# A change to a kernel

A Trainium2 kernel in Tile for eight cores. Each change is traced through the code before it is run; then its result is given, and at the end why.

## The inputs

From the reference program:

~~~python
D_MODEL = 2048
BATCH = 1
SEQ = 256
DEPTH = 1
RET_HEADS = 8
RET_DK = 128
RET_DV = 256
RET_CHUNK = 128
POOL_WINDOWS = (2, 4, 8, 16)
POOL_GROUPS = len(POOL_WINDOWS)
POOL_DIM = 1024
POOL_GDIM = POOL_DIM // POOL_GROUPS
N_BRANCH = 2
PEER_HEADS = 8
PEER_NKEYS = 128
PEER_N_EXPERTS = PEER_NKEYS * PEER_NKEYS
PEER_DKEY = 256
PEER_DHALF = PEER_DKEY // 2
PEER_TOPK = 16
PEER_BLOCK = 128
ROPE_BASE = 10000.0
EPS = 1e-6
Q_DIM = RET_HEADS * RET_DK
V_DIM = RET_HEADS * RET_DV
SPLITS = (Q_DIM, Q_DIM, V_DIM, V_DIM, POOL_DIM, N_BRANCH * D_MODEL)
IN_COLS = sum(SPLITS)
kernel_name = "hybrid_retention_pool_peer_block"
_drawn_inputs = setup_float32
def setup_float32(seed: int = 0) -> dict:
    key = jax.random.key(0)
    ks = jax.random.split(key, 16)
    f32 = jnp.float32
    nrm = lambda k, shape, scale: jax.random.normal(k, shape, f32) * scale
    return {
        "x": nrm(ks[0], (BATCH, SEQ, D_MODEL), 1.0),
        "norm1_w": 1.0 + nrm(ks[1], (DEPTH, D_MODEL), 0.02),
        "w_in": nrm(ks[2], (DEPTH, D_MODEL, IN_COLS), D_MODEL ** -0.5),
        "w_ret_o": nrm(ks[3], (DEPTH, V_DIM, D_MODEL), V_DIM ** -0.5),
        "w_pool_lin": nrm(ks[4], (DEPTH, POOL_GROUPS, POOL_GDIM, POOL_GDIM), POOL_GDIM ** -0.5),
        "pool_scale": 1.0 + nrm(ks[5], (DEPTH, POOL_DIM), 0.1),
        "w_pool_o": nrm(ks[6], (DEPTH, POOL_DIM, D_MODEL), POOL_DIM ** -0.5),
        "w_out": nrm(ks[7], (DEPTH, D_MODEL, D_MODEL), D_MODEL ** -0.5),
        "norm2_w": 1.0 + nrm(ks[8], (DEPTH, D_MODEL), 0.02),
        "peer_w_q": nrm(ks[9], (DEPTH, D_MODEL, PEER_HEADS * PEER_DKEY), D_MODEL ** -0.5),
        "peer_sub_keys": nrm(ks[10], (DEPTH, 2, PEER_NKEYS, PEER_DHALF), PEER_DHALF ** -0.5),
        "peer_u": nrm(ks[11], (DEPTH, PEER_N_EXPERTS, D_MODEL), D_MODEL ** -0.5),
        "peer_v": nrm(ks[12], (DEPTH, PEER_N_EXPERTS, D_MODEL), 0.5),
        "final_norm_w": 1.0 + nrm(ks[13], (D_MODEL,), 0.02),
    }
def setup_float32(seed=0):
    import zlib
    import numpy as np
    out = dict(_drawn_inputs(seed))
    spreads = {}
    factors = {}
    for name, (base, spread) in spreads.items():
        noise = np.random.default_rng([zlib.crc32(name.encode()), seed]).standard_normal(out[name].shape)
        drawn = base * np.exp(spread * noise) if base else spread * noise
        out[name] = __import__('jax').numpy.asarray(drawn.astype(out[name].dtype))
    for name, factor in factors.items():
        out[name] = (out[name] * factor).astype(out[name].dtype)
    return out
def setup_inputs():
    return {k: jnp.asarray(v).astype(jnp.bfloat16) for k, v in setup_float32(0).items()}
~~~

## The kernel

This version passes the check below. Parts that the changes do not touch are left out, as marked.

~~~python
import numpy as np
import ml_dtypes
from concourse import mybir
import concourse.bass as bass
from concourse.libnrt import PhysicalAddress, get_dma_mask_from_physical
bf = mybir.dt.bfloat16
f32 = mybir.dt.float32
u32 = mybir.dt.uint32
ACTF = mybir.ActivationFunctionType
OP = mybir.AluOpType
AX = mybir.AxisListType
R8 = ("core_a", "core_b", "hbm")
EPS = 1e-6
ENG = mybir.EngineType
NS4 = 24
def input_shard_spec():
    return {
        "w_ret_o": (None, None, R8),
        "w_pool_lin": (None, ("core_a", "core_b"), None, None),
        "pool_scale": (None, ("core_a", "core_b")),
        "w_pool_o": (None, None, R8),
        "w_out": (None, None, R8),
# ... lines 23 to 28 left out
def _tables():
# ... lines 30 to 35 left out
    for tt in range(2):
# ... lines 37 to 40 left out
    iota128 = np.tile(np.arange(128, dtype=np.float32), (128, 1))
# ... lines 42 to 66 left out
def kernel(tc, ins, outs):
    nc = tc.nc
    SP, ACT, V, PL, PE = nc.sync, nc.scalar, nc.vector, nc.gpsimd, nc.tensor
# ... lines 70 to 79 left out
    parp = pidp % 2
    parl = PL.partition_id() % 2
    x, w_in = ins["x"], ins["w_in"]
    with tc.sbuf_pool(name="sb", bufs=1) as sb, tc.psum_pool(name="ps", bufs=1) as ps:
        def T(shape, dt, name, tag=None, bufs=None):
            kw = {}
            if bufs is not None:
                kw["bufs"] = bufs
            return sb.tile(shape, dt, name=name, tag=tag or name, **kw)
        def PB(name):
            return ps.tile([128, 512], f32, name=name, tag="big", bufs=6)
        def PTR(name):
            return ps.tile([128, 1024], bf, name=name, tag="tr", bufs=2)
        DEP = mybir.DependencyInfo(mybir.DependencyClass.Sync, mybir.DependencyReason.DATA)
        chain = []
        gate = []
        def bulk(insts, depth):
            names = list(gate)
            del gate[:]
            if len(chain) >= depth:
                names += chain[-depth]
            for b in insts:
                for n in names:
                    tc.add_manual_dep(b.ins, n, DEP, reason="load order")
            chain.append([i.ins.name for i in insts])
        def hold(inst):
            gate.append(inst.ins.name)
        sbc = T([128, 256], bf, "sbc")
        xn = T([128, 2, 2048], bf, "xn", "s8", 4)
        xv = x[0].rearrange("(a p) d -> p a d", p=128)
        def load_x(eng, lo, hi):
            eng.dma_start(out=xn[:, :, lo:hi], in_=xv[:, :, lo:hi])
        load_x(SP, 0, 512)
        vst = T([16, 128], bf, "vst")
# ... lines 114 to 117 left out
        onesb = T([128, 128], bf, "onesb")
        PL.memset(onesb[:], 1.0)
        PL.affine_select(sbc[:, 0:128], onesb[:], [[1, 128]], OP.is_equal, 0.0, base=0, channel_multiplier=-1)
        PL.affine_select(sbc[:, 128:256], onesb[:], [[1, 128]], OP.is_ge, 0.0, base=0, channel_multiplier=-1)
        def W4(name):
            return T([128, 4, 512], bf, name, "s4", NS4)
        def ldw(dst, off, width, kq, nk):
            src = w_in[0, kq * 128:(kq + nk) * 128, bass.ds(off, width)]
            return SP.dma_start(out=dst, in_=src.rearrange("(k p) c -> p k c", p=128))
# ... lines 127 to 137 left out
        SP.dma_start(out=sfc[:], in_=d_sf.ap())
        cfc = T([128, 20], f32, "cfc")
        SP.dma_start(out=cfc[:], in_=d_cf.ap()[bass.ds(pid, 1)].rearrange("o p f -> p (o f)"))
        cbc = T([128, 544], bf, "cbc")
        n2b = T([128, 2], bf, "n2b")
        wP = T([128, 8, 256], bf, "wP", "s4", NS4)
        for kq in (0, 4):
            bulk([SP.dma_start(out=wP[:, kq:kq + 4, :], in_=w_in[0, bass.ds(par * 1024 + kq * 128, 512), bass.ds(pgrp * 256 + 6144, 256)].rearrange("(k p) c -> p k c", p=128))], 5)
        wlin = T([128, 2, 256], bf, "wlin")
        def ldhalves(name, off, depth):
            r = []
            for h in range(2):
                t = T([128, 8, 256], bf, f"{name}{h}", "s4", NS4)
                for q in (0, 4):
                    bulk([ldw(t[:, q:q + 4, :], off, 256, 8 * h + q, 4)], depth)
                r.append(t)
            return r
        wG = ldhalves("wG", pid * 256 + 4096, 5)
        SP.dma_start(out=cbc[:, 0:384], in_=d_cb.ap()[bass.ds(pid, 1), :, 0:384].rearrange("o p f -> p (o f)"))
        SP.dma_start(out=wlin[:], in_=ins["w_pool_lin"][0, 0].rearrange("(k p) c -> p k c", p=128))
        wCR = ldhalves("wCR", pid * 256 + 7168, 5)
        wCP = ldhalves("wCP", pid * 256 + 9216, 5)
        xo = T([128, 2, 256], bf, "xo")
        skn = T([128, 2, 128], bf, "skn")
        SP.dma_start(out=n2b[:], in_=ins["norm2_w"][0].rearrange("(p j) -> p j", j=2))
        def ldw8(name, key, hs=(0, 1)):
            r = []
            for h in hs:
                t = T([128, 8, 256], bf, f"{name}{h}", "s4", NS4)
                bulk([SP.dma_start(out=t[:], in_=ins[key][0, h * 1024:(h + 1) * 1024].rearrange("(k p) c -> p k c", p=128))], 3)
                r.append(t)
            return r
        wf = T([128, 256], bf, "wf")
        ur = []
        uspare = []
        def load_u(lo, hi):
            if not uspare:
                uspare.append(T([128, 4, 512], bf, "uspare", "s4", NS4))
            for i in range(lo, hi):
                t = T([128, 4, 512], bf, f"ur{i}", "s4", NS4)
                uv_ = ins["peer_u"][0, i * 128:(i + 1) * 128, :].rearrange("(m j) (a d) -> a j m d", m=4, a=4)
                for a in range(4):
                    bulk([SP.dma_start(out=t[32 * a:32 * a + 32], in_=uv_[a])], 7)
                ur.append(t)
        vv = []
        def load_v(lo, hi):
            for i in range(lo, hi):
                t = T([128, 2048], bf, f"vv{i}", "s4", NS4)
                for h in range(2):
                    bulk([SP.dma_start(out=t[:, h * 1024:(h + 1) * 1024], in_=ins["peer_v"][0, i * 128:(i + 1) * 128, h * 1024:(h + 1) * 1024])], 4)
                vv.append(t)
        identb = sbc[:, 0:128]
        tri = sbc[:, 128:256]
        iota128 = cbc[:, 400:528]
        iota16 = cbc[:, 528:544]
        cosT = sfc[:, 0:128].rearrange("p (a f) -> p a f", a=2)
        sinT = sfc[:, 128:256].rearrange("p (a f) -> p a f", a=2)
        identf = T([128, 128], f32, "identf")
        warm = T([1, 2], f32, "warm")
        PL.memset(warm[:], 0.0)
        ACT.activation(warm[:, 1:2], warm[:, 0:1], ACTF.Gelu)
        onef = T([128, 1], f32, "onef")
        PL.memset(onef[:], 1.0)
        mhalf = T([128, 2], f32, "mhalf")
        PL.memset(mhalf[:], -0.5)
        poolr = T([128, 8, 256], bf, "poolr")
        retr = T([128, 8, 512], bf, "retr")
        mixr = T([128, 2, 8, 256], bf, "mixr")
        zr = T([128, 2, 8, 256], bf, "zr")
        z2r = T([128, 2, 8, 1], f32, "z2r")
        msgr = T([128, 2, 8, 48], bf, "msgr")
        sr = T([128, 2, 8, 6], f32, "sr")
        CH = ((0, 64), (64, 64), (128, 64), (192, 40), (232, 24))
        zs = retr[:].rearrange("p r (j t) -> p (r j) t", j=2)
        Gr = mixr
        xr = retr[:].rearrange("p r f -> p (r f)")
        xr0 = xr[:, 0:2048].rearrange("p (r f) -> p r f", r=8)
        xr1 = [xr[:, 2048:4096].rearrange("p (r c) -> p r c", r=8)[:, :, lo:lo + n] for lo, n in CH]
        yr0 = zr[:, 0]
        ya = mixr[:, 0].rearrange("p r f -> p (r f)")
        yb = zr[:, 1].rearrange("p r f -> p (r f)")
        yr2x = [(ya if lo < 192 else yb)[:, 10 * (lo % 192):10 * (lo % 192 + n)].rearrange("p (r f) -> p r f", r=10) for lo, n in CH]
        yr2 = [y[:, 0:8, :] for y in yr2x]
        qkT = T([128, 3, 256], bf, "qkT")
        prr = T([128, 256], bf, "prr")
        outsh = [qkT[:, 1, :], prr[:], poolr[:], retr[:], mixr[:], zr[:], z2r[:], msgr[:], sr[:]]
        order = tc.manual_schedule(engines={ENG.PE, ENG.DVE, ENG.Activation, ENG.SP, ENG.Pool})
        with order, tc.collective(replica_groups=G8, shared_outs=outsh, sems=26) as cc:
            S = cc.sems
            AG = "R p f -> S p R f"
            A2A = "R p S f -> S p R f"
            def send(dst, src, sem, **kw):
                return cc.remote_dma_broadcast_einops(dst, src, remote_sem=sem, **kw)
            def pair_send(dst, src_of, sem):
                for arm in tc.SwitchCoreId([ENG.Pool], n=128):
                    me, to = arm.pa.phys, arm.pa.phys ^ 1
                    pa = PhysicalAddress.from_phys(to)
                    cc.remote_dma(dst, src_of(arm.logical % 2), remote_sem=sem, pid=pa.pnc, routing_id=pa.rid,
                                  dma_engine_mask=get_dma_mask_from_physical(me, to))
                return 16
            def rstd_of(ss, name):
                r = T([128, ss.shape[1]], f32, name)
                PL.tensor_scalar(r[:], ss, 1.0 / 2048, EPS, OP.mult, OP.add)
                PL.tensor_tensor(r[:], r[:], mhalf[:, 0:ss.shape[1]], OP.pow)
                return r
            def row_diag(r, name, parts):
                hi = T([128, 256], bf, name + "h", "f1", 8)
                if parts == 1:
                    for tt in range(2):
                        V.tensor_scalar(hi[:, tt * 128:(tt + 1) * 128], identb, r[:, tt:tt + 1], None, OP.mult)
                    return [hi]
                df = T([128, 256], f32, name + "f", "f1", 8)
                lo = T([128, 256], bf, name + "l", "f1", 8)
                for tt in range(2):
                    V.tensor_scalar(df[:, tt * 128:(tt + 1) * 128], identb, r[:, tt:tt + 1], None, OP.mult)
                V.tensor_copy(hi[:], df[:])
                V.tensor_tensor(lo[:], df[:], hi[:], OP.subtract)
                return [hi, lo]
            def row_bcast(dg, o, name):
                pb = PB(name + "p")
                for n, d in enumerate(dg):
                    PE.matmul(pb[:, 0:256], lhsT=onesb[:], rhs=d[:], start=(n == 0), stop=(n == len(dg) - 1))
                ACT.copy(o[:], pb[:, 0:256])
            def adv(gen, n):
                for _ in range(n):
                    next(gen, None)
            wz = T([128, 512], bf, "wz", "f1", 8)
            V.memset(wz[:], 0.0)
            pw = PB("pw")
            def warmup(n):
                for _ in range(n):
                    PE.matmul(pw[:], lhsT=wz[:, 0:128], rhs=wz[:], start=True, stop=True)
            warmup(7)
            ACT.copy(identf[:], identb)
            pt = PTR("pt_v")
            PE.transpose(pt[:, 0:16], vst[:], identb[0:16, 0:16])
            w1T = T([128, 16], f32, "w1T")
            V.tensor_copy(w1T[:], pt[:, 0:16])
            vT = T([128, 2], f32, "vT")
            xT = T([128, 16, 256], bf, "xT", "s8", 4)
            pA = [PB(f"pA{tt}") for tt in range(2)]
            ss1 = T([128, 2], f32, "ss1")
            ss1c = T([128, 2, 4], f32, "ss1c")
            junk = T([128, 512], bf, "junk", "f1", 8)
            def xtrans(kb):
                ptv = PTR(f"pt_x{kb}")[:].rearrange("p (k t) -> p k t", k=4)
                ptw = ptv if kb else ps.tile([128, 1024], bf, name="pt_x0b", tag="big", bufs=6)[:].rearrange("p (k t) -> p k t", k=4)
                for k in range(4):
                    for tt in range(2):
                        kk = kb * 4 + k
                        PE.transpose((ptv if k < 2 else ptw)[:, k, tt * 128:(tt + 1) * 128], xn[:, tt, kk * 128:(kk + 1) * 128], identb)
                if kb:
                    V.tensor_tensor(xT[:, kb * 4:kb * 4 + 4, :], ptv, w1T[:, kb * 4:kb * 4 + 4].unsqueeze(2).to_broadcast([128, 4, 256]), OP.mult)
                else:
                    V.tensor_tensor(xT[:, 0:2, :], ptv[:, 0:2], w1T[:, 0:2].unsqueeze(2).to_broadcast([128, 2, 256]), OP.mult)
                    for k in range(2, 4):
                        ACT.activation(xT[:, k, :], ptw[:, k, :], ACTF.Copy, scale=w1T[:, k:k + 1])
                for tt in range(2):
                    ACT.activation(junk[:], xn[:, tt, kb * 512:kb * 512 + 512], ACTF.Square, accum_out=ss1c[:, tt, kb:kb + 1])
            def qkv(kb, lo=0, hi=4):
                for k in range(kb * 4 + lo, kb * 4 + hi):
                    for tt in range(2):
                        PE.matmul(pA[tt][:], lhsT=xT[:, k, tt * 128:(tt + 1) * 128], rhs=wA[k // 4][:, k % 4, :], start=(k == 0), stop=(k == 15))
            xtrans(0)
            xtrans(1)
            qkv(0)
            xtrans(2)
            qkv(1)
            xtrans(3)
            qkv(2)
            qkv(3)
            V.tensor_reduce(ss1[:], ss1c[:], AX.X, OP.add)
            ACT.copy(xo[:], xn[:, :, bass.ds(pida * 256, 256)])
            rs1 = rstd_of(ss1[:], "rs1")
            hs1 = T([128, 2], f32, "hs1")
            PL.tensor_scalar(hs1[:], rs1[:], 0.5, None, OP.mult)
            qs1 = T([128, 2, 2], f32, "qs1")
            V.tensor_tensor(qs1[:], cfc[:, 0:4].rearrange("p (q t) -> p q t", q=2), rs1[:].unsqueeze(1).to_broadcast([128, 2, 2]), OP.mult)
            RB1 = T([128, 256], f32, "RB1")
            csq = T([128, 2, 2, 2, 64], f32, "csq", "s8", 4)
            sfv = sfc[:].rearrange("p (c a f) -> p c a f", c=2, a=2)
            for tt in range(2):
                for h in range(2):
                    V.tensor_scalar(csq[:, tt, :, h, :], sfv[:, :, tt, :], qs1[:, h, tt:tt + 1], None, OP.mult)
            vn = []
            for tt in range(2):
                vt = T([128, 256], bf, f"vn{tt}")
                vn.append(vt)
            ro = []
            for tt in range(2):
                a_ = T([128, 2, 2, 64], f32, f"ra{tt}", "f1", 8)
                b_ = T([128, 2, 2, 64], f32, f"rb{tt}", "f1", 8)
                o_ = T([128, 2, 2, 64], bf, f"ro{tt}", "f1", 8)
                src = pA[tt][:, 0:256].rearrange("p (q h f) -> p q h f", q=2, h=2)
                V.tensor_tensor(a_[:], src, csq[:, tt, 0].unsqueeze(2).to_broadcast([128, 2, 2, 64]), OP.mult)
                V.tensor_tensor(b_[:], src, csq[:, tt, 1].unsqueeze(2).to_broadcast([128, 2, 2, 64]), OP.mult)
                V.tensor_tensor(o_[:, :, 0, :], a_[:, :, 0, :], b_[:, :, 1, :], OP.subtract)
                V.tensor_tensor(o_[:, :, 1, :], b_[:, :, 0, :], a_[:, :, 1, :], OP.add)
                ro.append(o_)
            for tt in range(2):
                ACT.activation(vn[tt][:], pA[tt][:, 256:512], ACTF.Copy, scale=rs1[:, tt:tt + 1])
            pPin = PB("pPin")
            for tt in range(2):
                for k in range(8):
                    PE.matmul(pPin[:, tt * 256:tt * 256 + 256], lhsT=xT[:, bass.ds(parp * 8 + k, 1), tt * 128:(tt + 1) * 128].rearrange("p o t -> p (o t)"), rhs=wP[:, k, :], start=(k == 0), stop=(k == 7))
            pinn = T([128, 2, 256], bf, "pinn", "f1", 8)
            for tt in range(2):
                ACT.activation(pinn[:, tt, :], pPin[:, tt * 256:tt * 256 + 256], ACTF.Copy, scale=rs1[:, tt:tt + 1])
            pB_ = [PB(f"pB{tt}") for tt in range(2)]
            for k in range(16):
                for tt in range(2):
                    PE.matmul(pB_[tt][:, 0:256], lhsT=xT[:, k, tt * 128:(tt + 1) * 128], rhs=wG[k // 8][:, k % 8, :], start=(k == 0), stop=(k == 15))
                if k == 1:
                    pt = PTR("pt_qk")
                    for tt in range(2):
                        for q in range(2):
                            PE.transpose(pt[:, q * 256 + tt * 128:q * 256 + tt * 128 + 128], ro[tt][:, q].rearrange("p h f -> p (h f)"), identb)
                    PE.transpose(pt[:, 512:514], vst2[:], identb[0:2, 0:2])
                    hold(V.tensor_copy(qkT[:, 0:3:2, :], pt[:, 0:512].rearrange("p (q t) -> p q t", q=2)))
                    V.tensor_copy(vT[:], pt[:, 512:514])
                    nq = pair_send(qkT[:, 1, :], lambda c: qkT[:, 2 - 2 * c, :], S[24])
                    cc.wait_inc(S[24], nq, acquire=[qkT[:, 1, :]])
                if k == 3:
                    dg1 = row_diag(rs1, "RB1", 2)
                if k == 13:
                    pb1 = ps.tile([128, 512], f32, name="pb1", tag="tr", bufs=2)
# ... lines 364 to 374 left out
                    V.tensor_tensor(pooled[:, :, 0:16], pPv[:, :, 0:16], cfc[:, 4:20].unsqueeze(1).to_broadcast([128, 2, 16]), OP.mult)
                if k == 9:
                    pL = pP
                    for h in range(2):
                        for j in range(2):
                            PE.matmul(pL[:, h * 256:h * 256 + 256], lhsT=wlin[:, j, h * 128:(h + 1) * 128], rhs=pooled[:, j, :], start=(j == 0), stop=(j == 1))
                    pls = T([128, 2, 256], bf, "pls", "f1", 8)
                    for h in range(2):
                        b = ACT.activation(pls[:, h], pL[:, h * 256:h * 256 + 256], ACTF.Copy, scale=vT[:, h:1 + h])
                        if h == 0:
                            hold(b)
                    np_ = pair_send(prr[:], lambda c: pls[:, 1 - c, :], S[25])
                    cc.wait_inc(S[25], np_, acquire=[prr[:]])
            wpo = T([128, 8, 256], bf, "wpo", "s4", NS4)
            bulk([SP.dma_start(out=wpo[:], in_=ins["w_pool_o"][0].rearrange("(k p) c -> p k c", p=128))], 3)
            wro = ldw8("wro", "w_ret_o", (0,))
            SP.dma_start(out=skn[:], in_=ins["peer_sub_keys"][0].rearrange("a (k s) d -> (a k) s d", s=2))
            pS = pPin
            def qk(of, lo, hi):
                return qkT[:, bass.ds(parp + of, 1), lo:hi].rearrange("p o t -> p (o t)")
            PE.matmul(pS[:, 0:256], lhsT=qk(1, 0, 128), rhs=qk(0, 0, 256), start=True, stop=True)
            PE.matmul(pS[:, 256:384], lhsT=qk(1, 128, 256), rhs=qk(0, 128, 256), start=True, stop=True)
            ps3 = pS[:, 0:384].rearrange("p (b t) -> p b t", b=3)
            sT = T([128, 384], bf, "sT", "f1", 8)
            sT3 = sT[:].rearrange("p (b t) -> p b t", b=3)
            ACT.copy(sT3[:, 1, :], ps3[:, 1, :])
            V.tensor_tensor(sT3[:, 0:3:2, :], ps3[:, 0:3:2, :], tri.unsqueeze(1).to_broadcast([128, 2, 128]), OP.mult)
            plsum = T([128, 256], bf, "plsum", "f1", 8)
            PL.tensor_tensor(plsum[:], pls[:, bass.ds(parl, 1), :].rearrange("p o t -> p (o t)"), prr[:], OP.add)
            n0 = send(poolr[:], plsum[:], S[0], repeat=AG)
            gsig = T([128, 2, 4, 128], f32, "gts", "s8", 4)
            pC = {}
            def gate_unit(part, tt, n):
                if tt == 0 and n == 0:
                    pC[part] = PB(f"pC{part}")
                wC = (wCR, wCP)[part]
                o = tt * 256 + n * 128
                for k in range(16):
                    PE.matmul(pC[part][:, o:o + 128], lhsT=wC[k // 8][:, k % 8, n * 128:(n + 1) * 128], rhs=xT[:, k, tt * 128:(tt + 1) * 128], start=(k == 0), stop=(k == 15))
            def gate_out(part):
                g = gsig[:, :, 2 * part:2 * part + 2, :]
                V.tensor_tensor(g, pC[part][:].rearrange("p (a n t) -> p a n t", a=2, n=2), RB1[:].rearrange("p (a t) -> p a t", a=2).unsqueeze(2).to_broadcast([128, 2, 2, 128]), OP.mult)
                ACT.activation(g, g, ACTF.Tanh, scale=0.5)
            gate_unit(0, 0, 0)
            pR = PB("pR")
            PE.matmul(pR[:, 0:256], lhsT=sT[:, 0:128], rhs=vn[0][:], start=True, stop=True)
            PE.matmul(pR[:, 256:512], lhsT=sT[:, 128:256], rhs=vn[0][:], start=True, stop=False)
            PE.matmul(pR[:, 256:512], lhsT=sT[:, 256:384], rhs=vn[1][:], start=False, stop=True)
            bst = T([128, 2, 6], f32, "bst")
            mv = T([128, 2, 2], f32, "mv")
            sg = T([128, 2, 256], f32, "sg", "f2", 5)
            gr = T([128, 2, 256], f32, "gr", "f2", 5)
            gn = T([128, 2, 256], f32, "gn", "f2", 5)
            retn = T([128, 2, 256], bf, "retn", "f1", 8)
            for tt in range(2):
                ACT.activation(sg[:, tt, :], pB_[tt][:, 0:256], ACTF.Tanh, scale=hs1[:, tt:tt + 1])
            for tt in range(2):
                V.scalar_tensor_tensor(gr[:, tt, :], sg[:, tt, :], 1.0, pB_[tt][:, 0:256], OP.add, OP.mult)
            for tt in range(2):
                V.bn_stats(bst[:, tt, :], pR[:, tt * 256:(tt + 1) * 256])
            for tt in range(2):
                V.bn_aggr(mv[:, tt, :], bst[:, tt, :])
            grs = T([128, 2], f32, "grs")
            PL.tensor_scalar(grs[:], mv[:, :, 1], EPS, None, OP.add)
            PL.tensor_tensor(grs[:], grs[:], mhalf[:], OP.pow)
            PL.tensor_tensor(grs[:], grs[:], hs1[:], OP.mult)
            for tt in range(2):
                V.scalar_tensor_tensor(gn[:, tt, :], pR[:, tt * 256:(tt + 1) * 256], mv[:, tt, 0:1], gr[:, tt, :], OP.subtract, OP.mult)
            for tt in range(2):
                V.tensor_scalar(retn[:, tt], gn[:, tt, :], grs[:, tt:tt + 1], None, OP.mult)
            gate_unit(0, 0, 1)
            gate_unit(0, 1, 0)
            retT = T([128, 512], bf, "retT", "f1", 8)
            pt = PTR("pt_ret")
            gate_unit(0, 1, 1)
            for tt in range(2):
                for j in range(2):
                    PE.transpose(pt[:, j * 256 + tt * 128:j * 256 + tt * 128 + 128], retn[:, tt, j * 128:(j + 1) * 128], identb)
            hold(V.tensor_copy(retT[:], pt[:, 0:512]))
            wro += ldw8("wro", "w_ret_o", (1,))
            gate_out(0)
            n1 = send(retr[:], retT[:], S[1], repeat=AG)
            cc.wait_inc(S[0], n0, acquire=[poolr[:]])
            cc.wait_inc(S[1], n1, acquire=[retr[:]])
            wou = ldw8("wou", "w_out")
            wqq = []
            wqv = ins["peer_w_q"][0].rearrange("(p n) c -> p n c", n=16)
            def load_wq(n):
                if n % 2 == 0:
                    wqq.append(T([128, 8, 256], bf, f"wqq{n // 2}", "s4", NS4))
                m = n % 2 * 4
                bulk([SP.dma_start(out=wqq[n // 2][:, m:m + 4, :], in_=wqv[:, n * 4:n * 4 + 4, :])], 3)
            xoT = T([128, 2, 256], bf, "xoT")
            pt = PTR("pt_xo")
            for j in range(2):
                for tt in range(2):
                    PE.transpose(pt[:, j * 256 + tt * 128:j * 256 + tt * 128 + 128], xo[:, tt, :].rearrange("p (c s) -> p s c", s=2)[:, j, :], identb)
            ACT.copy(xoT[:], pt[:, 0:512].rearrange("p (j t) -> p j t", j=2))
            for tt, n in ((0, 0), (0, 1), (1, 0), (1, 1)):
                gate_unit(1, tt, n)
            gate_out(1)
            def yret(pY, tt, j, hs=(0, 1)):
                o_ = tt * 256 + j * 128
                for k in range(8 * hs[0], 8 * hs[-1] + 8):
                    o = (k % 2) * 256 + tt * 128
                    PE.matmul(pY[j][:, o_:o_ + 128], lhsT=wro[k // 8][:, k % 8, j * 128:(j + 1) * 128], rhs=retr[:, k // 2, o:o + 128], start=(k == 0), stop=(k == 15))
            def ypool(pY, tt):
                for j in range(2):
                    for k in range(8):
                        PE.matmul(pY[:, j * 128:j * 128 + 128], lhsT=wpo[:, k, j * 128:(j + 1) * 128], rhs=poolr[:, k, tt * 128:tt * 128 + 128], start=(k == 0), stop=(k == 7))
            mps = {}
            def poolpart(tt):
                for j in range(2):
                    mp = T([128, 128], f32, f"mp{tt}{j}", "f1", 8)
                    V.scalar_tensor_tensor(mp[:], gsig[:, tt, 2 + j], 1.0, pYP[tt][:, j * 128:j * 128 + 128], OP.add, OP.mult)
                    mps[tt, j] = mp
            def mixpart(tt, j):
                m1 = T([128, 128], f32, f"m1{tt}{j}", "f2", 5)
                mixT = T([128, 128], bf, f"mixT{tt}{j}", "f1", 8)
                V.scalar_tensor_tensor(m1[:], gsig[:, tt, j], 1.0, pYR[j][:, tt * 256 + j * 128:tt * 256 + j * 128 + 128], OP.add, OP.mult)
                b = V.tensor_tensor(mixT[:], m1[:], mps[tt, j][:], OP.add)
                sem = S[(2, 23, 14, 20)[2 * tt + j]]
                dst = mixr[:, tt, :, j * 128:(j + 1) * 128]
                n2 = send(dst, mixT[:], sem, repeat=AG)
                cc.wait_inc(sem, n2, acquire=[dst])
                return b
            load_wq(0)
            pYP = [PB(f"pYP{tt}") for tt in range(2)]
            pYR = [PB(f"pYR{j}") for j in range(2)]
            ypool(pYP[0], 0)
            for j in range(2):
                yret(pYR, 0, j, (0,))
            ypool(pYP[1], 1)
            poolpart(0)
            poolpart(1)
            yret(pYR, 0, 0, (1,))
            mixpart(0, 0)
            yret(pYR, 0, 1, (1,))
            hold(mixpart(0, 1))
            load_wq(1)
            yret(pYR, 1, 0)
            mixpart(1, 0)
            yret(pYR, 1, 1)
            b = mixpart(1, 1)
            hold(b)
            load_wq(2)
            def uplace(i):
                return (ur[i - 1] if i else uspare[0])[:].rearrange("p m d -> p (m d)")
            def utrans(i, parts=1, fs=None):
                n = 8 // parts
                for f in fs or range(0, 8, n):
                    V.transpose(uplace(i).bitcast(f32).rearrange("p (f m j) -> p m f j", f=8, m=4)[:, :, f:f + n, :], ur[i][:].bitcast(f32).rearrange("p m (h f) -> p m f h", f=8)[:, :, f:f + n, :])
            def uw(i, k):
                return uplace(i).rearrange("p (f e s) -> p f s e", f=8, s=2)[:, k // 2, k % 2, :]
            def sumsq(tt):
                for j in range(2):
                    PE.matmul(pSS[:, tt:tt + 1], lhsT=sq[:, j, tt * 128:(tt + 1) * 128], rhs=onesb[:, 0:1], start=(j == 0), stop=(j == 1))
                V.tensor_copy(ssp[:, tt:tt + 1], pSS[:, tt:tt + 1])
                sem = S[13 if tt == 0 else 18]
                n = send(z2r[:, tt], ssp[:, tt:tt + 1], sem, repeat=AG)
                cc.wait_inc(sem, n, acquire=[z2r[:, tt]])
            n2T = T([128, 2], f32, "n2T")
            V.tensor_copy(n2T[:], n2b[:])
            x1T = T([128, 2, 256], f32, "x1T")
            sq = T([128, 2, 256], bf, "sq", "f1", 8)
            pSS = PB("pSS")
            ssp = T([128, 2], f32, "ssp")
            def x1mm(pX, tt, j, kj):
                for r in range(8):
                    k = 2 * r + kj
                    PE.matmul(pX[j][:, 0:128], lhsT=wou[k // 8][:, k % 8, :].rearrange("p (c s) -> p s c", s=2)[:, j, :], rhs=mixr[:, tt, r, kj * 128:kj * 128 + 128], start=(k == 0), stop=(k == 15))
            def zpart(pX, tt, j):
                ts = slice(tt * 128, tt * 128 + 128)
                zT = T([128, 128], bf, f"zT{tt}{j}", "f1", 8)
                V.scalar_tensor_tensor(x1T[:, j, ts], pX[j][:, 0:128], 0.5, xoT[:, j, ts], OP.mult, OP.add)
                b = V.tensor_scalar(zT[:], x1T[:, j, ts], n2T[:, j:j + 1], None, OP.mult)
                sem = S[(3 if j == 0 else 21) if tt == 0 else (15 if j == 0 else 22)]
                dst = zr[:, tt, :, j * 128:(j + 1) * 128]
                n3 = send(dst, zT[:], sem, repeat="R (i g) f -> S (R i) g f", sizes={"g": 8})
                cc.wait_inc(sem, n3, acquire=[dst])
                if j == 1:
                    ACT.activation(sq[:, :, ts], x1T[:, :, ts], ACTF.Square)
                return b
            pX = [PB(f"pX0{j}") for j in range(2)]
            x1mm(pX, 0, 0, 0)
            x1mm(pX, 0, 1, 0)
            for j in range(2):
                x1mm(pX, 0, j, 1)
                b = zpart(pX, 0, j)
            load_wq(3)
            hold(b)
            load_u(0, 1)
            pX = [PB(f"pX1{j}") for j in range(2)]
            x1mm(pX, 1, 0, 0)
            x1mm(pX, 1, 1, 0)
            sumsq(0)
            for j in range(2):
                x1mm(pX, 1, j, 1)
                b = zpart(pX, 1, j)
            ss2 = T([128, 2], f32, "ss2")
            hs2 = T([128, 2], f32, "hs2")
            RB2 = T([128, 256], bf, "RB2")
            dg2 = T([128, 256], bf, "dg2", "f1", 8)
            rs2s = {}
            def n2red(tt):
                return V.tensor_reduce(ss2[:, tt:tt + 1], z2r[:, tt].rearrange("p r o -> p (r o)"), AX.X, OP.add)
            def n2pow(tt):
                rs2s[tt] = rstd_of(ss2[:, tt:tt + 1], f"rs2{tt}")
                PL.tensor_scalar(hs2[:, tt:tt + 1], rs2s[tt][:], 0.5, None, OP.mult)
            def diag2(tt):
                V.tensor_scalar(dg2[:, tt * 128:(tt + 1) * 128], identb, rs2s[tt][:, 0:1], None, OP.mult)
            def bcast2(tt):
                pb = PB(f"RB2{tt}p")
                PE.matmul(pb[:, 0:128], lhsT=onesb[:], rhs=dg2[:, tt * 128:(tt + 1) * 128], start=True, stop=True)
                ACT.copy(RB2[:, tt * 128:(tt + 1) * 128], pb[:, 0:128])
            def zscale(tt, gs_=(0, 4), m=4, eng=V):
                for g in gs_:
                    eng.tensor_tensor(zs[:, 2 * g:2 * g + 2 * m, tt * 128:(tt + 1) * 128].rearrange("p (g j) t -> p g j t", j=2), zr[:, tt, g:g + m, :].rearrange("p g (j t) -> p g j t", j=2), RB2[:, tt * 128:(tt + 1) * 128].unsqueeze(1).unsqueeze(1).to_broadcast([128, m, 2, 128]), OP.mult)
            s_sb = T([128, 2, 2, 128], f32, "s_sb", "f2", 5)
            qfs = [T([128, 2, 128], f32, f"qf{tt}", "f1", 8) for tt in range(2)]
            qTs = [T([128, 2, 2, 128], bf, f"qT{tt}", "f1", 8) for tt in range(2)]
            pqs = {}
            def qmm(tt, kj, mid=None):
                if kj == 0:
                    pqs[tt] = [PB(f"pq{tt}{a}") for a in range(2)]
                pq = pqs[tt]
                for a in range(2):
                    if a == 1 and mid is not None:
                        mid()
                    for r in range(8):
                        k = 2 * r + kj
                        PE.matmul(pq[a][:, 0:128], lhsT=wqq[k // 8][:, k % 8, a * 128:a * 128 + 128], rhs=zr[:, tt, r, kj * 128:kj * 128 + 128], start=(k == 0), stop=(k == 15))
            def qev(tt, mid=None):
                for a in range(2):
                    if a == 1 and mid is not None:
                        mid()
                    ACT.copy(qfs[tt][:, a], pqs[tt][a][:, 0:128])
                    ACT.copy(qTs[tt][:, a, 0], pqs[tt][a][:, 0:128])
                    PL.tensor_tensor(qTs[tt][:, a, 1], qfs[tt][:, a], qTs[tt][:, a, 0], OP.subtract)
            def score(tt, evac=True):
                psc = PB(f"psc{tt}")
                pscs[tt] = psc
                for a in range(2):
                    for h in range(2):
                        PE.matmul(psc[:, a * 128:(a + 1) * 128], lhsT=qTs[tt][:, a, h], rhs=skT[:, a, :], start=(h == 0), stop=(h == 1))
                if evac:
                    score_out(tt)
            pscs = {}
            def score_out(tt):
                ACT.copy(s_sb[:, tt], pscs[tt][:, 0:256].rearrange("p (a k) -> p a k", a=2))
            x1n = T([128, 2, 256], f32, "x1n")
            pt1 = {}
            def x1nt(tt):
                pt1[tt] = PB(f"pt1{tt}")
                for j in range(2):
                    PE.transpose(pt1[tt][:, j * 128:j * 128 + 128], x1T[:, j, tt * 128:(tt + 1) * 128], identf[:])
            def x1ne(tt):
                ACT.copy(x1n[:, tt].rearrange("p (c s) -> p s c", s=2), pt1[tt][:, 0:256].rearrange("p (s c) -> p s c", s=2))
# ... lines 633 to 665 left out
            def umm(i, halves=1, mid=None):
# ... lines 667 to 671 left out
                for b in range(halves):
# ... lines 673 to 676 left out
                    if halves == 2 and b == 0:
                        zscale(1, (0, 2, 4), 2)
                        zscale(1, (6,), 2, PL)
                        score(1)
                if h == 1:
                    ACT.activation(gA[:, i - 1:i + 1, :], pa[:].rearrange("p (h t) -> p h t", h=2), ACTF.Gelu)
            NEG = -3.0e38
            def topk(tt):
# ... lines 685 to 702 left out
                yield
                V.tensor_tensor(cand[:], vals[:, 0, :].unsqueeze(2).to_broadcast([128, 16, 16]), vals[:, 1, :].unsqueeze(1).to_broadcast([128, 16, 16]), OP.add)
                yield
                V.max_index(idx[:, 1, 0:8], vals[:, 1, 0:8], s_sb[:, tt, 1, :])
# ... lines 707 to 725 left out
                V.tensor_scalar(eg[:], best[:], best[:, 0:1], None, OP.subtract)
                ACT.activation(eg[:], eg[:], ACTF.Tanh, scale=hs2[:, tt:tt + 1])
                yield
                pab = T([128, 2, 16], u32, f"pab{tt}", "pab", 2)
# ... lines 730 to 733 left out
                idxb = T([128, 2, 16], bf, f"idxb{tt}", "idxb", 2)
                PL.tensor_copy(idxb[:], idx[:])
                pabb = T([128, 2, 16], bf, f"pabb{tt}", "pabb", 2)
                V.tensor_copy(pabb[:], pab[:])
                yield
                eq = T([128, 2, 16, 16], bf, f"eq{tt}", "f1", 8)
                V.tensor_scalar(en[:], eg[:], -1.0, 1.0, OP.mult, OP.add)
                yield
                V.tensor_tensor(eq[:], pabb[:].unsqueeze(3).to_broadcast([128, 2, 16, 16]), iota16.unsqueeze(1).unsqueeze(1).to_broadcast([128, 2, 16, 16]), OP.is_equal)
                yield
                V.reciprocal(en[:], en[:])
                yield
                (V if tt else PL).tensor_tensor(eq[:], eq[:], idxb[:].unsqueeze(2).to_broadcast([128, 2, 16, 16]), OP.mult)
                yield
                V.scalar_tensor_tensor(eg[:], eg[:], 1.0, en[:], OP.add, OP.mult)
                yield
                V.tensor_reduce(es[:, 0:1], eg[:], AX.X, OP.add)
                yield
                V.reciprocal(es[:, 1:2], es[:, 0:1])
# ... lines 753 to 755 left out
                with nc.allow_low_precision("indices below 128 are exact in bf16"):
                    V.tensor_reduce(msg[:, 0:2, :], eq[:], AX.X, OP.add)
                    yield
                n4 = send(msgr[:, tt], msg[:].rearrange("p c k -> p (c k)"), S[4 + tt], repeat=AG)
# ... lines 760 to 764 left out
            def select_mv(tt):
                mvr = T([128, 3, 8, 16], bf, f"mvr{tt}", "mvr", 2)
                ACT.copy(mvr[:], msgr[:, tt].rearrange("p r (g k) -> p g r k", g=3))
                sels[tt] = mvr
# ... lines 769 to 781 left out
            def onehots(tt, lo):
                sel, OH = sels[tt], OHs[tt]
                n = 8
                def pairb(c):
                    return sel[:, c, lo:lo + n, :].unsqueeze(2).to_broadcast([128, n, 64, 2])
                OI = OH[:, 0, lo:lo + n, :].rearrange("p t (a b) -> p t a b", b=2)
                OJ = OH[:, 1, lo:lo + n, :].rearrange("p t (a b) -> p t a b", b=2)
# ... lines 789 to 791 left out
                else:
                    for t in range(lo, lo + n):
                        ACT.activation(OH[:, 1, t, :], iota128, ACTF.Abs, bias=sels["j"][:, t:t + 1], scale=-1.0)
                    for h in range(lo, lo + n, 4):
                        ACT.activation(OH[:, 1, h:h + 4, :], OH[:, 1, h:h + 4, :], ACTF.Relu, bias=onef[:, 0:1], scale=-1.0)
                V.tensor_tensor(OI, OI, pairb(2), OP.mult)
            def gmm(tt, lo):
                OH = OHs[tt]
                gsv = gs[:, tt].rearrange("p s (i t) -> p (s i) t", i=16)
                for tb in range(lo, lo + 8, 4):
                    pg = PB(f"pg{tt}{tb}")
                    for t in range(4):
                        PE.matmul(pg[:, t * 128:(t + 1) * 128], lhsT=OH[:, 1, tb + t, :], rhs=OH[:, 0, tb + t, :], start=True, stop=True)
                    ACT.copy(gsv[:, :, tb:tb + 4].rearrange("p i t -> p t i"), pg[:].rearrange("p (t i) -> p t i", t=4))
            def gsend(tt):
                n = send(Gr[:, tt], gs[:, tt], S[6 + tt], rearrange=A2A)
                cc.wait_inc(S[6 + tt], n, acquire=[Gr[:, tt]])
            W = gA
            def wmul(tt, lo, hi):
                for i in range(lo, hi, 2):
                    w_ = W[:, i:i + 2, tt * 128:(tt + 1) * 128].rearrange("p i (r t) -> p i r t", r=8)
                    V.tensor_tensor(w_, w_, Gr[:, tt].rearrange("p r (i t) -> p i r t", i=16)[:, i:i + 2], OP.mult)
            load_v(0, 7)
            def u_step(i, gen, n):
                utrans(i)
                adv(gen, n)
                umm(i)
                if i < 9:
                    load_v(i + 7, i + 8)
# ... lines 821 to 869 left out
            def vmm(pY, tt, lo, n, i):
                rv = vv[i][:].rearrange("p (r c) -> p r c", r=8)[:, :, lo:lo + n]
                PE.matmul(pY[:, 0:8 * n].rearrange("p (r c) -> p r c", r=8), lhsT=W[:, i, tt * 128:(tt + 1) * 128], rhs=rv, start=(i == 0), stop=(i == 15))
# ... lines 873 to 875 left out
            ssq = T([128, 2, 6], f32, "ssq")
            PL.memset(ssq[:], 0.0)
            PL.memset(ssq[:, :, 5:6], EPS / 8)
            ot = T([128, 2, 2048], bf, "ot", "s8", 4)
            ov = outs[0][0].rearrange("(a p) d -> p a d", p=128)
            def reduce_part(src, tt, lo, n, slot):
                if tt == 0:
                    ysum = T([128, 256], f32, "ysum")
                    V.tensor_reduce(ysum[:, 0:n], src, AX.X, OP.add)
                    V.tensor_tensor(x2[:, tt, lo:lo + n], ysum[:, 0:n], x1n[:, tt, lo:lo + n], OP.add)
                else:
                    V.tensor_reduce(x2[:, tt, lo:lo + n], src, AX.X, OP.add)
                V.tensor_tensor(xw[:, tt, lo:lo + n], x2[:, tt, lo:lo + n], wf[:, lo:lo + n], OP.mult)
                j = T([128, 256], bf, f"sqj{tt}{lo}", "sqj", 2)
                ACT.activation(j[:, 0:n], x2[:, tt, lo:lo + n], ACTF.Square, scale=2048.0 ** -0.5, accum_out=ssq[:, tt, slot:slot + 1])
            def final(tt):
                ss3 = T([128, 1], f32, f"ss3{tt}")
                V.tensor_reduce(ss3[:], sr[:, tt].rearrange("p r s -> p (r s)"), AX.X, OP.add)
                rs3 = T([128, 1], f32, f"rs3{tt}")
                ACT.activation(rs3[:], ss3[:], ACTF.Sqrt)
                V.reciprocal(rs3[:], rs3[:])
                if tt == 0:
                    V.tensor_scalar(ot[:, 0, :], xr[:, 0:2048], rs3[:, 0:1], None, OP.mult)
                    SP.dma_start(out=ov[:, 0, :], in_=ot[:, 0, :])
                else:
                    o1, x1_ = ot[:, 1, :], xr[:, 2048:4096]
                    ACT.activation(o1[:, 1536:2048], x1_[:, 1536:2048], ACTF.Copy, scale=rs3[:, 0:1])
                    for lo, hi in ((0, 384), (384, 960), (960, 1536)):
                        V.tensor_scalar(o1[:, lo:hi], x1_[:, lo:hi], rs3[:, 0:1], None, OP.mult)
# ... lines 905 to 907 left out
            for i in range(16):
# ... lines 909 to 915 left out
                if i == 11:
                    gmm(1, 8)
                    gsend(1)
                    ACT.activation(warm[:, 1:2], warm[:, 0:1], ACTF.Sqrt)
                    wmul(1, 0, 16)
                    for y, (lo, n) in zip(yr2x, CH):
# ... lines 922 to 929 left out
            def vq(q):
                lo, n = CH[q]
                pY = PB(f"pY1{q}")
                for i in range(16):
                    vmm(pY, 1, lo, n, i)
                ys1 = T([128, 8, n], bf, f"ys1{q}", "f1", 8)
                ACT.copy(ys1[:], pY[:, 0:8 * n].rearrange("p (r c) -> p r c", r=8))
                inc = send(yr2[q], ys1[:], S[9 + q if q < 4 else 19], rearrange=A2A)
                cc.wait_inc(S[9 + q if q < 4 else 19], inc, acquire=[yr2[q]])
            def r1(q):
                lo, n = CH[q]
                reduce_part(yr2x[q].rearrange("p r f -> p f r"), 1, lo, n, q)
                return send(xr1[q], xw[:, 1, lo:lo + n], S[17], repeat=AG)
# ... lines 943 to 961 left out
~~~

## The check

Each version is built for the chip and then run in the instruction-level simulator with its race detector on. The run must end, and the outputs must be finite and agree with the reference within bounds. A version can fail by a data race, a semaphore race, a deadlock, NaN or inf, wrong values, a read of memory that it has not written, or a refusal by the build. The simulator fills memory that was never written with NaN and refuses most reads of bytes that still belong to an earlier tile. Tile gives a tile its slot at its first write; tiles of one tag take their slots in the order in which the code first writes them, while other ready work may be reordered; a deadlock over slots is found when the kernel is built. The race detector takes semaphore waits and drains, with what follows from them, as order. Queue order serves between TensorE's matmuls and transposes, except in the row-tile case below; on another engine it does not order a compute instruction's write after an earlier compute instruction's read, whatever the distance. It also counts as data races, when nothing orders them, two engines on one PSUM bank and 32-partition quadrant, reads included; two matmuls from different row tiles of one tiling mode into one bank and quadrant; and two Pool instructions in which different Q7 cores both read or both write the same 16 partitions, the cores being counted from each operand's start partition. A wait on an engine's compute instruction covers its earlier compute instructions. Most reads of SBUF or PSUM bytes last written under another tensor's name are refused, padding included.

## Change 1, to the kernel above

~~~diff
--- before.py
+++ after.py
@@ -198,8 +198,6 @@
         ACT.activation(warm[:, 1:2], warm[:, 0:1], ACTF.Gelu)
         onef = T([128, 1], f32, "onef")
         PL.memset(onef[:], 1.0)
-        mhalf = T([128, 2], f32, "mhalf")
-        PL.memset(mhalf[:], -0.5)
         poolr = T([128, 8, 256], bf, "poolr")
         retr = T([128, 8, 512], bf, "retr")
         mixr = T([128, 2, 8, 256], bf, "mixr")
@@ -237,8 +235,7 @@
                 return 16
             def rstd_of(ss, name):
                 r = T([128, ss.shape[1]], f32, name)
-                PL.tensor_scalar(r[:], ss, 1.0 / 2048, EPS, OP.mult, OP.add)
-                PL.tensor_tensor(r[:], r[:], mhalf[:, 0:ss.shape[1]], OP.pow)
+                PL.tensor_scalar(r[:], ss, EPS, -0.5, OP.add, OP.pow)
                 return r
             def row_diag(r, name, parts):
                 hi = T([128, 256], bf, name + "h", "f1", 8)
@@ -293,7 +290,7 @@
                     for k in range(2, 4):
                         ACT.activation(xT[:, k, :], ptw[:, k, :], ACTF.Copy, scale=w1T[:, k:k + 1])
                 for tt in range(2):
-                    ACT.activation(junk[:], xn[:, tt, kb * 512:kb * 512 + 512], ACTF.Square, accum_out=ss1c[:, tt, kb:kb + 1])
+                    ACT.activation(junk[:], xn[:, tt, kb * 512:kb * 512 + 512], ACTF.Square, scale=2048.0 ** -0.5, accum_out=ss1c[:, tt, kb:kb + 1])
             def qkv(kb, lo=0, hi=4):
                 for k in range(kb * 4 + lo, kb * 4 + hi):
                     for tt in range(2):
@@ -435,8 +432,7 @@
             for tt in range(2):
                 V.bn_aggr(mv[:, tt, :], bst[:, tt, :])
             grs = T([128, 2], f32, "grs")
-            PL.tensor_scalar(grs[:], mv[:, :, 1], EPS, None, OP.add)
-            PL.tensor_tensor(grs[:], grs[:], mhalf[:], OP.pow)
+            PL.tensor_scalar(grs[:], mv[:, :, 1], EPS, -0.5, OP.add, OP.pow)
             PL.tensor_tensor(grs[:], grs[:], hs1[:], OP.mult)
             for tt in range(2):
                 V.scalar_tensor_tensor(gn[:, tt, :], pR[:, tt * 256:(tt + 1) * 256], mv[:, tt, 0:1], gr[:, tt, :], OP.subtract, OP.mult)
@@ -553,7 +549,7 @@
                 n3 = send(dst, zT[:], sem, repeat="R (i g) f -> S (R i) g f", sizes={"g": 8})
                 cc.wait_inc(sem, n3, acquire=[dst])
                 if j == 1:
-                    ACT.activation(sq[:, :, ts], x1T[:, :, ts], ACTF.Square)
+                    ACT.activation(sq[:, :, ts], x1T[:, :, ts], ACTF.Square, scale=2048.0 ** -0.5)
                 return b
             pX = [PB(f"pX0{j}") for j in range(2)]
             x1mm(pX, 0, 0, 0)
~~~

### Trace

1. Hunks in order.
 (a) The tile `mhalf` [128, 2] f32 and its `PL.memset(mhalf[:], -0.5)` are deleted.
 (b) `rstd_of` drops from two Pool instructions to one, `PL.tensor_scalar(r[:], ss, EPS, -0.5, OP.add, OP.pow)`; the 1/2048 factor is gone from it.
 (c) The Square in `xtrans` gets `scale=2048.0 ** -0.5`, writing `junk` and `ss1c`.
 (d) `grs` drops from three Pool instructions to two.
 (e) The Square in `zpart` gets the same scale, writing `sq`.
 No semaphore, PSUM bank, tag or index changes.

2. Hunk (a): does a reader of `mhalf` remain? The printed readers were `mhalf[:, 0:ss.shape[1]]` in `rstd_of` and `mhalf[:]` in the `grs` lines, and the diff removes both. `row_diag`, `n2pow` and `final` do not name it. The memset stood alone between `PL.memset(onef[:], 1.0)` and the declaration of `poolr`, so no wait on another buffer leaves with it. SBUF use falls by a tile.

3. Hunk (b), argument order. The old line `PL.tensor_scalar(r[:], ss, 1.0 / 2048, EPS, OP.mult, OP.add)` fixes the signature as out, in, scalar one, scalar two, op0, op1. The new line therefore gives (ss + EPS) ** -0.5. The old pair gave (ss/2048 + EPS) ** -0.5. They agree only if every `ss` now arrives divided by 2048.

4. Which callers feed it? One is `rs1 = rstd_of(ss1[:], "rs1")`, the other `rstd_of(ss2[:, tt:tt + 1], f"rs2{tt}")` in `n2pow`. `final` does not call it; it takes `ACTF.Sqrt` of `ss3`, whose squares were already scaled by `2048.0 ** -0.5` in `reduce_part`.

5. First caller. `xtrans` runs for kb = 0, 1, 2, 3, each for tt = 0, 1, filling `ss1c[:, tt, kb:kb + 1]`. Trip kb=0 covers columns 0 to 511, kb=2 covers 1024 to 1535, kb=3 covers 1536 to 2047. All eight cells come from the one changed line, so no unscaled partial is mixed in. The Trainium skill's ScalarE page gives `func(scale * in + bias)`, so each element is x²/2048, and the accumulator adds fp32 results. `V.tensor_reduce(ss1[:], ss1c[:], AX.X, OP.add)` then yields the mean of squares, near 1. `hs1`, `qs1` and the row scales read `rs1`, which is unchanged in value.

6. Second caller. `zpart` at j == 1 writes `sq[:, :, ts]` for both j halves of one token tile, and `sumsq(tt)` contracts them with `onesb` through `pSS` into `ssp`, which is sent to `z2r` and reduced over eight ranks by `n2red`. Both tt = 0 and tt = 1 go through the same Square line. Each rank adds 256 of 2048 columns, so `ss2` is the mean. Could bf16 `sq` lose anything at the smaller size? Values near 1/2048 keep the same relative precision and sit far above the exponent floor; rounding merely falls at different mantissas, since the factor 2048 is a power of two up to the fp32 rounding of its root.

7. Does any other reader of the squares want the old size? `junk` has no reader among the printed lines, `sq` is read by `sumsq` alone, and `ss1`, `ss2` feed only the two reductions. Some of topk and other lines are left out, so nothing is assumed there; the printed `topk` lines use `hs2`, which derives from `rs2s`.

8. Hunk (d). `mv[:, :, 1]` is the variance of the retention row, shape [128, 2], as before. The new line gives (var + EPS) ** -0.5, equal to the old two. The following multiply by `hs1` still reads `grs` on Pool; all operands start at partition 0, so each Q7 core rereads its own 16 partitions, and Tile's dependency tracking covers the write and read.

9. Is the instruction legal? Both operands are f32 in SBUF, and Pool touches no PSUM. `OP.pow` already ran on Pool in tensor_tensor, and two-op tensor_scalar with immediates already ran there too. Their combination is new; the Trainium skill does not say it is barred, which leaves a small residual doubt. NaN would need a negative base: squares and variance are non-negative, and EPS is added before the power.

10. Order of the new neighbours: `rs1` waits on the DVE reduce of `ss1`, and `hs1` follows it on Pool; the old intermediate in-place read-modify-write of `r` is gone, so there are fewer hazards. The ACT scale is an immediate, adding no buffer.

11. Weighing: no fault found. The riskiest new access is Pool's tensor_scalar with `OP.pow` reading `ss`; its values are closed by the scaled Square lines in `xtrans` and `zpart`, which feed both callers. The forecast is a pass, with refusal of the pow form as the remaining risk.

Verdict before the run: it passes the check (chance of passing: 88 in 100).

### Result

The version was refused by the build.

~~~text
AssertionError: tensor_scalar on nc.gpsimd: op0=add and op1=pow must each be one of bypass, add, subtract, mult, max, min, is_equal, is_gt, is_ge, is_le, is_lt, the Pool engine's TENSOR_SCALAR op set (neuron-cc: NCC_IXCG966 "Instruction engine check failed (Pool)"; a bit-vector op pair is a Vector-engine-only form there, NCC_IBIR766). not_equal and the bit-vector ops run on nc.vector.tensor_scalar; divide, pow, mod and abs_max on neither engine's tensor_scalar
~~~

## Trying a fix

The build refuses `tensor_scalar` on `nc.gpsimd` with op0=add and op1=pow: pow is outside Pool's listed set, and the message bars it from the Vector engine's `tensor_scalar` too. Two lines of the change have this form, in `rstd_of` and at `grs`. Step 9 joined two precedents, pow in `tensor_tensor` and two immediates in `tensor_scalar`, which do not license their combination. A repair must supply the exponent as a tensor, so `mhalf` and its memset return. To keep `rstd_of` at one instruction, EPS must already be in `ss`: a fifth column of `ss1c` supplies it to `ss1`, and EPS / 8 from each of eight ranks supplies it to `ss2`. The variance has no such earlier sum, so `grs` takes its add and `tensor_tensor` pow back.

~~~diff
--- before.py
+++ after.py
@@ -199,4 +199,6 @@
         onef = T([128, 1], f32, "onef")
         PL.memset(onef[:], 1.0)
+        mhalf = T([128, 2], f32, "mhalf")
+        PL.memset(mhalf[:], -0.5)
         poolr = T([128, 8, 256], bf, "poolr")
         retr = T([128, 8, 512], bf, "retr")
@@ -236,5 +238,5 @@
             def rstd_of(ss, name):
                 r = T([128, ss.shape[1]], f32, name)
-                PL.tensor_scalar(r[:], ss, EPS, -0.5, OP.add, OP.pow)
+                PL.tensor_tensor(r[:], ss, mhalf[:, 0:ss.shape[1]], OP.pow)
                 return r
             def row_diag(r, name, parts):
@@ -275,5 +277,6 @@
             pA = [PB(f"pA{tt}") for tt in range(2)]
             ss1 = T([128, 2], f32, "ss1")
-            ss1c = T([128, 2, 4], f32, "ss1c")
+            ss1c = T([128, 2, 5], f32, "ss1c")
+            PL.memset(ss1c[:, :, 4:5], EPS)
             junk = T([128, 512], bf, "junk", "f1", 8)
             def xtrans(kb):
@@ -433,5 +436,6 @@
                 V.bn_aggr(mv[:, tt, :], bst[:, tt, :])
             grs = T([128, 2], f32, "grs")
-            PL.tensor_scalar(grs[:], mv[:, :, 1], EPS, -0.5, OP.add, OP.pow)
+            PL.tensor_scalar(grs[:], mv[:, :, 1], EPS, None, OP.add)
+            PL.tensor_tensor(grs[:], grs[:], mhalf[:], OP.pow)
             PL.tensor_tensor(grs[:], grs[:], hs1[:], OP.mult)
             for tt in range(2):
@@ -526,5 +530,5 @@
                 for j in range(2):
                     PE.matmul(pSS[:, tt:tt + 1], lhsT=sq[:, j, tt * 128:(tt + 1) * 128], rhs=onesb[:, 0:1], start=(j == 0), stop=(j == 1))
-                V.tensor_copy(ssp[:, tt:tt + 1], pSS[:, tt:tt + 1])
+                V.tensor_scalar(ssp[:, tt:tt + 1], pSS[:, tt:tt + 1], EPS / 8, None, OP.add)
                 sem = S[13 if tt == 0 else 18]
                 n = send(z2r[:, tt], ssp[:, tt:tt + 1], sem, repeat=AG)
~~~

No printed `tensor_scalar` then carries pow; both powers use the `tensor_tensor` form of the passing kernel. The reduce adds four scaled partials and one EPS column, all five written, and eight ranks add eight times EPS / 8, so both means receive EPS once. The new risks are the memset beside ScalarE's accumulator writes, which touch other columns, and the tiny wider tile. A left-out reader of `ss1c` or `ssp` is unlikely, so a pass is expected. Chance of passing: 90 in 100.

The patched version passed the check.

The run confirms that the build takes the patched version and that every check passes; it was not run on a chip. The patch cures the fault for the check, and `rstd_of` keeps its single Pool instruction and the scaled squares. It gives up the removal of `mhalf` and the shorter `grs` pair, and adds a small Pool memset on `ss1c`. The hunks ran together, so none is proven alone. That no left-out line reads `ss1c` or `ssp` stays a guess. The section before the run says that a repair must supply the exponent as a tensor; that holds only for a repair that keeps pow on Pool, since `final` gets the same power from `ACTF.Sqrt` and `V.reciprocal`.

## Why change 1 failed

The message supplies the deciding rule: an ALU op is admitted per instruction and per engine, so pow in one Pool instruction says nothing of pow in another. Before the change, the printed lines used `OP.pow` only through `PL.tensor_tensor(..., mhalf..., OP.pow)`, and their Pool `tensor_scalar` calls used mult and add alone. The tile `mhalf` protected them.

On a chip. The build refuses this version, so no program exists and nothing reaches a chip.

On a chip. The build refuses this version, so no program exists and nothing reaches a chip.

The trace in hindsight. Step 9 went wrong where it found the combination "new" and left it as "a small residual doubt", which closed the step on the absence of a rule.

The printed code gave a warning, not the op list: the earlier kernel kept a tile of -0.5 solely to feed `tensor_tensor`, although a spare op slot stood beside the add in the `grs` line. The set itself appears only in the message.

Step 8 checked only values, shape, partitions and dependencies for the `grs` line and missed the same op. The scaling argument of steps 3 to 5 stands, and that of step 6 too, but not the reason that step 6 gives about rounding: a power-of-two factor keeps the mantissas, so only the rounding of the root and of the product can move them. The patched version keeps the scaled squares and passes. Step 7 has `ss1` and `ss2` the wrong way round: the two reductions write them, and the `rstd_of` calls read them. Neither slip bears on the refusal. Step 11 did name the right instruction as the riskiest, and ranked it too low.

To carry over. When a change moves an ALU op into another instruction or onto another engine, check the op against the set for that instruction and engine; the message admits pow in neither the Pool nor the Vector `tensor_scalar`.
